# A change to a kernel

A Trainium2 kernel in raw Bass for eight cores. Each change is traced through the code before it is run; then its result is given, and at the end why.

## The reference

~~~python
import math
import jax, jax.numpy as jnp
from jax import lax
import numpy as np
D_MODEL = 1024
BATCH = 8
SEQ = 2048
DEPTH = 2
F32 = jnp.float32
EPS = 1e-6
N_SUB = 3
D_FF = ((8 * D_MODEL // 3 + 127) // 128) * 128
FFN_RES_WEIGHT = 0.5
D_MIX = D_MODEL
POOL_WINDOWS = (2, 4, 8, 16)
N_POOL = len(POOL_WINDOWS)
POOL_WIDTH = D_MIX // 2
POOL_GD = POOL_WIDTH // N_POOL
SGU_WIDTH = D_MIX // 2
SGU_HEADS = 4
SGU_HD = SGU_WIDTH // SGU_HEADS
CHUNK = 128
SSM_WIDTH = D_MIX
SSM_GROUP = 16
SSM_GROUPS = SSM_WIDTH // SSM_GROUP
SSM_STATE = 64
DT_MIN = 1e-3
DT_MAX = 1e-1
N_EVEN = (DEPTH + 1) // 2
N_ODD = DEPTH // 2
kernel_name = 'hybrid_pool_sgu_s5_macaron_adaln'
def rmsnorm(x, g):
    xf = x.astype(F32)
    y = xf * lax.rsqrt(jnp.mean(xf * xf, axis=-1, keepdims=True) + EPS)
    return (y * g.astype(F32)).astype(x.dtype)
def sublayer(x, fn, mod_k, g_pre, g_post, res_weight):
    shift, scale, gate = mod_k[:, 0, None, :], mod_k[:, 1, None, :], mod_k[:, 2, None, :]
    h = rmsnorm(x, g_pre) * (1.0 + scale) + shift
    y = rmsnorm(fn(h), g_post)
    return x + res_weight * gate * y
def swiglu(h, w_in, w_out):
    a, b = jnp.split(h @ w_in, 2, axis=-1)
    return (jax.nn.silu(a) * b) @ w_out
def pool_mixer(a, w_group, ch_scale):
    s_len = a.shape[1]
    cs = jnp.cumsum(a.astype(F32), axis=1)
    pos = jnp.arange(1, s_len + 1, dtype=F32)[None, :, None]
    diffs = []
    for g, w in enumerate(POOL_WINDOWS):
        sl = slice(g * POOL_GD, (g + 1) * POOL_GD)
        c_g = cs[..., sl]
        lagged = jnp.pad(c_g, ((0, 0), (w, 0), (0, 0)))[:, :s_len]
        mean = (c_g - lagged) / jnp.minimum(pos, float(w))
        diffs.append(mean - a[..., sl].astype(F32))
    d = jnp.stack(diffs, axis=2).astype(a.dtype)
    y = jnp.einsum('bsgi,gio->bsgo', d, w_group)
    return y.reshape(a.shape) * ch_scale
def sgu_mixer(z, ln_g, ln_b, w_s, b_s):
    u, v = jnp.split(z, 2, axis=-1)
    bsz, s_len, _ = u.shape
    vf = v.astype(F32).reshape(bsz, s_len, SGU_HEADS, SGU_HD)
    mu = jnp.mean(vf, axis=-1, keepdims=True)
    var = jnp.mean(jnp.square(vf - mu), axis=-1, keepdims=True)
    vn = ((vf - mu) * lax.rsqrt(var + EPS)).reshape(bsz, s_len, SGU_WIDTH) * ln_g + ln_b
    vn = vn.astype(u.dtype).reshape(bsz, s_len // CHUNK, CHUNK, SGU_HEADS, SGU_HD)
    causal = jnp.tril(jnp.ones((CHUNK, CHUNK), dtype=bool))
    w = jnp.where(causal[None], w_s, 0.0)
    s = jnp.einsum('hts,bcshd->bcthd', w, vn) + b_s.T[None, None, :, :, None]
    return u * s.reshape(bsz, s_len, SGU_WIDTH)
def s5_mixer(u, lam_re, lam_im, b_re, b_im, c_re, c_im, d_skip, log_dt, w_glu):
    bsz, s_len, _ = u.shape
    lam = lax.complex(lam_re.astype(F32), lam_im.astype(F32))
    dt = jnp.exp(log_dt.astype(F32))[:, None]
    lam_bar = jnp.exp(lam * dt)
    bmat = lax.complex(b_re.astype(F32), b_im.astype(F32))
    b_bar = ((lam_bar - 1.0) / lam)[..., None] * bmat
    cmat = lax.complex(c_re.astype(F32), c_im.astype(F32))
    uf = u.astype(F32)
    ug = uf.reshape(bsz, s_len, SSM_GROUPS, SSM_GROUP).astype(jnp.complex64)
    bu = jnp.einsum('gpn,bsgn->bsgp', b_bar, ug)
    a_seq = jnp.broadcast_to(lam_bar, (1, s_len) + lam_bar.shape)
    def combine(left, right):
        a_l, x_l = left
        a_r, x_r = right
        return a_r * a_l, a_r * x_l + x_r
    _, states = lax.associative_scan(combine, (a_seq, bu), axis=1)
    y = jnp.einsum('gnp,bsgp->bsgn', cmat, states).real.reshape(bsz, s_len, SSM_WIDTH)
    y = y + d_skip.astype(F32) * uf
    g = jax.nn.gelu(y).astype(u.dtype)
    a, b = jnp.split(g @ w_glu, 2, axis=-1)
    return a * jax.nn.sigmoid(b)
def setup_inputs(seed: int = 0) -> dict:
    key = jax.random.key(seed)
    ks = iter(jax.random.split(key, 32))
    def nrm(shape, scale):
        return jax.random.normal(next(ks), shape, F32) * scale
    D = D_MODEL
    x = nrm((BATCH, SEQ, D), 1.0)
    c = nrm((BATCH, D), 1.0)
    ada_w = nrm((DEPTH, D, N_SUB * 3 * D), 0.5 * D ** -0.5)
    ada_b = nrm((DEPTH, N_SUB * 3 * D), 0.02)
    norm_pre = 1.0 + nrm((DEPTH, N_SUB, D), 0.02)
    norm_post = 1.0 + nrm((DEPTH, N_SUB, D), 0.02)
    ffn_w_in = nrm((DEPTH, 2, D, 2 * D_FF), D ** -0.5)
    ffn_w_out = nrm((DEPTH, 2, D_FF, D), D_FF ** -0.5)
    ab_w_in = nrm((N_EVEN, D, POOL_WIDTH + 2 * SGU_WIDTH), D ** -0.5)
    pool_w = nrm((N_EVEN, N_POOL, POOL_GD, POOL_GD), POOL_GD ** -0.5)
    pool_scale = 1.0 + nrm((N_EVEN, POOL_WIDTH), 0.1)
    sgu_ln_g = 1.0 + nrm((N_EVEN, SGU_WIDTH), 0.02)
    sgu_ln_b = nrm((N_EVEN, SGU_WIDTH), 0.02)
    sgu_w = nrm((N_EVEN, SGU_HEADS, CHUNK, CHUNK), 0.5 * CHUNK ** -0.5)
    sgu_b = 1.0 + nrm((N_EVEN, SGU_HEADS, CHUNK), 0.02)
    ab_w_out = nrm((N_EVEN, POOL_WIDTH + SGU_WIDTH, D), (POOL_WIDTH + SGU_WIDTH) ** -0.5)
    ssm_w_in = nrm((N_ODD, D, SSM_WIDTH), D ** -0.5)
    n_idx = jnp.arange(SSM_STATE, dtype=F32)
    ssm_lam_re = -0.5 + nrm((N_ODD, SSM_GROUPS, SSM_STATE), 0.01)
    ssm_lam_im = jnp.pi * n_idx + nrm((N_ODD, SSM_GROUPS, SSM_STATE), 0.01)
    ssm_b_re = nrm((N_ODD, SSM_GROUPS, SSM_STATE, SSM_GROUP), (2 * SSM_GROUP) ** -0.5)
    ssm_b_im = nrm((N_ODD, SSM_GROUPS, SSM_STATE, SSM_GROUP), (2 * SSM_GROUP) ** -0.5)
    ssm_c_re = nrm((N_ODD, SSM_GROUPS, SSM_GROUP, SSM_STATE), SSM_STATE ** -0.5)
    ssm_c_im = nrm((N_ODD, SSM_GROUPS, SSM_GROUP, SSM_STATE), SSM_STATE ** -0.5)
    ssm_d = nrm((N_ODD, SSM_WIDTH), 1.0)
    ssm_log_dt = jax.random.uniform(next(ks), (N_ODD, SSM_GROUPS), F32,
                                    math.log(DT_MIN), math.log(DT_MAX))
    ssm_w_glu = nrm((N_ODD, SSM_WIDTH, 2 * D), SSM_WIDTH ** -0.5)
    return {'x': x, 'c': c, 'ada_w': ada_w, 'ada_b': ada_b,
            'norm_pre': norm_pre, 'norm_post': norm_post,
            'ffn_w_in': ffn_w_in, 'ffn_w_out': ffn_w_out,
            'ab_w_in': ab_w_in, 'pool_w': pool_w, 'pool_scale': pool_scale,
            'sgu_ln_g': sgu_ln_g, 'sgu_ln_b': sgu_ln_b, 'sgu_w': sgu_w, 'sgu_b': sgu_b,
            'ab_w_out': ab_w_out, 'ssm_w_in': ssm_w_in,
            'ssm_lam_re': ssm_lam_re, 'ssm_lam_im': ssm_lam_im,
            'ssm_b_re': ssm_b_re, 'ssm_b_im': ssm_b_im,
            'ssm_c_re': ssm_c_re, 'ssm_c_im': ssm_c_im,
            'ssm_d': ssm_d, 'ssm_log_dt': ssm_log_dt, 'ssm_w_glu': ssm_w_glu}
def reference(x, c, ada_w, ada_b, norm_pre, norm_post, ffn_w_in, ffn_w_out,
              ab_w_in, pool_w, pool_scale, sgu_ln_g, sgu_ln_b, sgu_w, sgu_b, ab_w_out,
              ssm_w_in, ssm_lam_re, ssm_lam_im, ssm_b_re, ssm_b_im, ssm_c_re, ssm_c_im,
              ssm_d, ssm_log_dt, ssm_w_glu):
    cond = jax.nn.silu(c)
    for l in range(DEPTH):
        mod = (cond @ ada_w[l] + ada_b[l]).reshape(-1, N_SUB, 3, D_MODEL)
        i = l // 2
        x = sublayer(x, lambda h: swiglu(h, ffn_w_in[l, 0], ffn_w_out[l, 0]),
                     mod[:, 0], norm_pre[l, 0], norm_post[l, 0], FFN_RES_WEIGHT)
        if l % 2 == 0:
            def mix(h):
                z = h @ ab_w_in[i]
                y_a = pool_mixer(z[..., :POOL_WIDTH], pool_w[i], pool_scale[i])
                y_b = sgu_mixer(jax.nn.gelu(z[..., POOL_WIDTH:]), sgu_ln_g[i], sgu_ln_b[i],
                                sgu_w[i], sgu_b[i])
                return jnp.concatenate([y_a, y_b], axis=-1) @ ab_w_out[i]
        else:
            def mix(h):
                return s5_mixer(h @ ssm_w_in[i], ssm_lam_re[i], ssm_lam_im[i],
                                ssm_b_re[i], ssm_b_im[i], ssm_c_re[i], ssm_c_im[i],
                                ssm_d[i], ssm_log_dt[i], ssm_w_glu[i])
        x = sublayer(x, mix, mod[:, 1], norm_pre[l, 1], norm_post[l, 1], 1.0)
        x = sublayer(x, lambda h: swiglu(h, ffn_w_in[l, 1], ffn_w_out[l, 1]),
                     mod[:, 2], norm_pre[l, 2], norm_post[l, 2], FFN_RES_WEIGHT)
    return x
~~~

## The kernel

This version passes the check below. Parts that the changes do not touch are left out, as marked.

~~~python
import contextlib
import numpy as np
import concourse.bass as bass
import concourse.mybir as mybir
from concourse.bass_utils import run_bass_kernel_spmd
F32 = mybir.dt.float32
BF16 = mybir.dt.bfloat16
AF = mybir.ActivationFunctionType
ALU = mybir.AluOpType
D = 1024
S = 2048
HS = 1024
DFF = 2816
NM = 22
EPS = 1e-6
ENGS = ("pe", "act", "dve", "pool", "sp")
ORDER = [(0, 0, 0.5), (0, 1, 1.0), (0, 2, 0.5), (1, 0, 0.5), (1, 1, 1.0), (1, 2, 0.5)]
GRAN = 256
SLACK = 700.0
TABLE_SET = {AF.Silu: "silu", AF.Sin: "silu", AF.Ln: "nle", AF.Exp: "nle", AF.Gelu_apprx_tanh: "gelu", AF.Sigmoid: "sig"}
def heap_push(h, item):
    h.append(item)
# ... lines 23 to 44 left out
    def __init__(self, ap, key, n, space, f32, far=False):
        self.ap, self.key, self.n, self.space, self.f32, self.far = ap, key, n, space, f32, far
class Prog:
    def __init__(self, nc):
        self.nc = nc
        self.ops = []
# ... lines 51 to 54 left out
    def granules(self, keys):
        out = []
        for name, lo, hi in keys:
            out.extend((name, g) for g in range(lo // GRAN, (hi + GRAN - 1) // GRAN))
        return out
    def op(self, eng, fn, reads=(), writes=(), chan=None, cost=100.0, cls=1, fset=None, nbytes=0, batch=None, tgt=0.0, after=(), slack=SLACK):
        i = len(self.ops)
        deps = set(after)
# ... lines 63 to 106 left out
        ops = self.ops
# ... lines 108 to 170 left out
    def emit(self, final_wait_eng="sp"):
        nc = self.nc
        ops = [self.ops[i] for i in self.seq]
# ... lines 174 to 211 left out
        with contextlib.ExitStack() as st:
            esem = {e: st.enter_context(nc.semaphore("s_" + e)) for e in ENGS}
            csem = {c: st.enter_context(nc.semaphore("c_%d" % i)) for i, c in enumerate(total)}
# ... lines 215 to 239 left out
class Sb:
    def __init__(self, handle, name, nbytes):
        self.name, self.nbytes = name, nbytes
        self.h = {True: handle, False: handle.bitcast(BF16)}
    def view(self, off, dims, f32, p0, np_):
        sz = 4 if f32 else 2
        if off % sz:
            raise ValueError("alignment")
        w = self.nbytes // sz
        e = off // sz
        lo = e + sum(min(0, s * (c - 1)) for s, c in dims)
        hi = e + sum(max(0, s * (c - 1)) for s, c in dims) + 1
        if lo < 0 or hi > w:
            raise ValueError("%s: %d to %d of %d" % (self.name, lo, hi, w))
        ap = bass.AP(self.h[f32], p0 * w + e, [[w, np_]] + [list(d) for d in dims])
        n = 1
        for _, c in dims:
            n *= c
        return View(ap, (self.name, lo * sz, hi * sz), n, "sb", f32, abs(dims[-1][0]) * sz >= 32)
    def f(self, off, dims, p0=0, np_=128):
        return self.view(off, dims, True, p0, np_)
    def b(self, off, dims, p0=0, np_=128):
        return self.view(off, dims, False, p0, np_)
def build():
    nc = bass.Bass("TRN2", target_bir_lowering=False)
    def din(name, shape):
        return nc.dram_tensor(name, list(shape), F32, kind="ExternalInput").ap()
# ... lines 267 to 274 left out
    d_abp = din("abp_r", [2, 128, 2048])
    d_abu = din("abu_r", [2, 128, 2048])
    d_abv = din("abv_r", [2, 128, 2048])
# ... lines 278 to 297 left out
    Ud = [nc.dram_tensor("Ud_scr%d" % p, [8192, 128], BF16, kind="Internal").ap() for p in range(2)]
    Yd = [nc.dram_tensor("Yd_scr%d" % p, [8192, 128], BF16, kind="Internal").ap() for p in range(2)]
    Td = nc.dram_tensor("Td_scr", [128, 8192], BF16, kind="Internal").ap()
    Kd = nc.dram_tensor("Kd_scr", [16, 64 * 240], BF16, kind="Internal").ap()
    Bd = nc.dram_tensor("Bd_scr", [128, 8192], BF16, kind="Internal").ap()
    Cd = nc.dram_tensor("Cd_scr", [128, 8192], BF16, kind="Internal").ap()
    Xs = [nc.dram_tensor("Xs_scr%d" % p, [1024, 1024], F32, kind="Internal").ap() for p in range(2)]
    Ad = nc.dram_tensor("Ad_scr", [128, 672], F32, kind="Internal").ap()
    d_out = nc.dram_tensor("outT", [D, S], F32, kind="ExternalOutput").ap()
    st = contextlib.ExitStack()
    with st:
        def sb(name, nbytes):
            return Sb(st.enter_context(nc.sbuf_tensor(name, [128, nbytes // 4], F32)), name, nbytes)
        NRING = 5
        X = sb("xT_sb", 65536)
        U = sb("Ureg", 45056)
        Y = sb("Yreg", 32768)
        H = [sb("HA", 16384), sb("HB", 16384)]
        RING = sb("ring", NRING * 4096)
        SQ = sb("sqt", 2048)
        RS = sb("rstd", 8192)
        COND = sb("cond", 2048)
        CST = sb("consts", 3840)
        ps_t = st.enter_context(nc.psum_tensor("ps", [128, 4096], F32))
        ps_h = {True: ps_t, False: ps_t.bitcast(BF16)}
        def PS(bank, col=0, dims=((1, 512),), f32=True, p0=0, np_=128):
            w = 4096 if f32 else 8192
            per = w // 8
            ap = bass.AP(ps_h[f32], p0 * w + bank * per + col, [[w, np_]] + [list(d) for d in dims])
            n = 1
            for _, c in dims:
                n *= c
            hi = col + sum(s * (c - 1) for s, c in dims)
            return View(ap, ("ps", bank * GRAN, (bank + hi // per + 1) * GRAN), n, "ps", f32)
        P = Prog(nc)
        def keys(*views):
            return [v.key for v in views if isinstance(v, View)]
        def raw(v):
            return v.ap if isinstance(v, View) else v
        def rw(outs, ins):
            r = keys(*ins)
            return r, keys(*outs) + [k for k in r if k[0] == "ps"]
        def mm(o, l, r, start=True, stop=True, cls=0, after=(), slack=SLACK):
            P.op("pe", lambda e: e.matmul(o.ap, l.ap, r.ap, start=start, stop=stop), reads=keys(l, r), writes=keys(o),
                 cost=max(0.8 * l.n, r.n / 2.4 + 2.2) * (4 if r.f32 else 1), cls=cls, after=after, slack=slack)
        def tr(o, i, ident, cls=-1):
            P.op("pe", lambda e: e.transpose(o.ap, i.ap, ident.ap), reads=keys(i, ident), writes=keys(o), cost=120.0, cls=cls, slack=2500.0)
        def act(o, i, func, bias=0.0, scale=1.0, cls=1, after=()):
            r, w = rw([o], [i, bias, scale])
            c = 186.0 + 0.833 * i.n + (93.0 if isinstance(bias, View) else 0) + (93.0 if isinstance(scale, View) else 0)
            if i.far or o.far:
                c += 0.85 * i.n
            P.op("act", lambda e: e.activation(out=o.ap, in_=i.ap, func=func, bias=raw(bias), scale=raw(scale)),
                 reads=r, writes=w, cost=c, cls=cls, fset=TABLE_SET.get(func), after=after)
        def tt(o, a, b, op, cls=1):
            r, w = rw([o], [a, b])
            P.op("dve", lambda e: e.tensor_tensor(out=o.ap, in0=a.ap, in1=b.ap, op=op), reads=r, writes=w,
                 cost=(a.n * (1.75 if o.far else 1.0) + 151) / 0.96, cls=cls)
        def stt(o, a, s, b, op0, op1, cls=1):
            r, w = rw([o], [a, s, b])
            P.op("dve", lambda e: e.scalar_tensor_tensor(out=o.ap, in0=a.ap, scalar=raw(s), in1=b.ap, op0=op0, op1=op1),
                 reads=r, writes=w, cost=(a.n + 200) / 0.96, cls=cls)
        def ts(o, a, s1, s2, op0, op1=None, cls=1):
            r, w = rw([o], [a, s1, s2])
            if op1 is None:
                fn = lambda e: e.tensor_scalar(out=o.ap, in0=a.ap, scalar1=raw(s1), scalar2=None, op0=op0)
            else:
                fn = lambda e: e.tensor_scalar(out=o.ap, in0=a.ap, scalar1=raw(s1), scalar2=raw(s2), op0=op0, op1=op1)
            P.op("dve", fn, reads=r, writes=w, cost=(a.n / 2 + 151) / 0.96, cls=cls)
        def plus(o, a, b):
            P.op("pool", lambda e: e.tensor_tensor(out=o.ap, in0=a.ap, in1=b.ap, op=ALU.add), reads=keys(a, b), writes=keys(o),
                 cost=250.0 + 2.2 * a.n)
        def cp(o, a, cls=1):
            r, w = rw([o], [a])
            P.op("dve", lambda e: e.tensor_copy(out=o.ap, in_=a.ap), reads=r, writes=w, cost=(a.n / 2 + 151) / 0.96, cls=cls)
        def ms(o, val, cls=1):
            P.op("dve", lambda e: e.memset(o.ap, val), writes=keys(o), cost=(o.n + 100) / 0.96, cls=cls)
        def dma(q, o, i, chan, batch, nbytes, reads=(), writes=(), cls=1, tgt=0.0, after=()):
            P.op(q, lambda e: e.dma_start(out=raw(o), in_=raw(i)), reads=list(reads) + keys(i), writes=list(writes) + keys(o),
                 chan=chan, batch=batch, cost=530.0 if q == "pool" else 400.0, nbytes=nbytes, cls=cls, tgt=tgt, after=after)
# ... lines 378 to 392 left out
        ident = CST.b(o_ident, [[1, 128]])
        def own(v, nm, i, n):
            v.key = (nm, i * GRAN, (i + n) * GRAN)
            return v
        def modc(s, i, n=1):
            v = CST.f(o_mod + (s * 24 + i) * 4, [[1, n]])
            return own(v, "mod0", i, n) if s == 0 else v
        def gsc(s, k, n=1):
            v = CST.f(o_gs + (s * 8 + k) * 4, [[1, n]])
            return own(v, "gs0", k, n) if s == 0 else v
        coefc = lambda s, k, n=1: CST.f(o_coef + (s * 8 + k) * 4, [[1, n]])
        x_at = lambda k, t, n=512: X.f((t // HS) * 32768 + k * 4096 + (t % HS) * 4, [[1, n]])
        h_at = lambda p, k, t, n=512: H[p].b(k * 2048 + t * 2, [[1, n]])
        y_at = lambda k, nn, n=512, yb=None: (yb or Y).f(k * 4096 + nn * 2048, [[1, n]])
        u_at = lambda m, nn: U.b(m * 2048 + nn * 1024, [[1, 512]])
        ring_n = [0]
        batch_n = [0]
        def bat():
            batch_n[0] += 1
            return batch_n[0]
        def ring_load(src, n, f32=False, after=()):
            if f32:
                s = NRING - 1
            else:
                s = ring_n[0] % (NRING - 1)
                ring_n[0] += 1
            v = (RING.f if f32 else RING.b)(s * 4096, [[1, n]])
            dma("sp" if f32 else "pool", v, src, ("ring", s, f32), bat(), 128 * n * 4, after=after)
            return s
        rb = lambda s, off, n=128: RING.b(s * 4096 + off * 2, [[1, n]])
# ... lines 423 to 425 left out
        dma("sp", ctmp, d_c, "cond", b0, 524288)
        def load_x(n, after=()):
            b = bat()
            for k in range(8):
                dma("sp", x_at(k, n * 512), d_x[k * 128:(k + 1) * 128, n * 512:(n + 1) * 512], "x%d" % n, b, 262144, after=after)
# ... lines 431 to 448 left out
        bs = bat()
        for o_, src, n in ((o_adab, d_adab, 144), (o_npre, d_npre, 48), (o_npost, d_npost, 48), (o_inv, d_invfix, 16),
                           (o_psc, d_pscale, 4), (o_lng, d_lng, 4), (o_lnb, d_lnb, 4)):
# ... lines 452 to 473 left out
        mod_acc = [0.0]
        def mod_feed(rate):
            mod_acc[0] += rate
            while mod_queue and (mod_acc[0] >= 1.0 or mod_queue[0][1] in ("a", "b")):
                s_, mt = mod_queue.pop(0)
                if mt == "a":
                    mod_fin(s_, 0)
                elif mt == "b":
                    mod_fin(s_, 1)
                else:
                    l, sub, _ = ORDER[s_]
                    slot = ring_load(d_ada[l, sub * 24 + mt], 1024, f32=True)
                    mod_tile(s_, mt, RING.f(slot * 4096, [[1, 1024]]))
                    mod_acc[0] -= 1.0
        def mod_need(s_, part):
            while (s_, part) in mod_queue:
                mod_acc[0] = max(mod_acc[0], 0.0)
                mod_feed(1.0)
        sq_n = [0]
        PRE_CHAIN = ()
        POST_CHAIN = ((0, 0), (0, 1), (2, 0), (2, 1), (3, 0), (3, 1), (5, 1))
        def stat_to(chain, i, acc, n=512):
            if chain and i == 0:
                return acc
            sq_n[0] += 1
            return SQ.b((sq_n[0] % 2) * 1024, [[1, n]])
        def stat(chain, i, bank, acc, q, slack=SLACK, after=()):
            if not chain or i >= 6:
                if chain and i == 6:
                    plus(q, acc, q)
                mm(bank, ones, q, start=(i == (6 if chain else 0)), stop=(i == 7), cls=-1, slack=slack if not chain or slack > SLACK else 4000.0, after=after)
            elif i > 0:
                plus(acc, acc, q)
        def pre_norm(s, p, yb=None):
            mod_need(s, "a")
            for nn in range(2):
                pre_stats(s, p, nn)
            for nn in range(2):
                pre_rstd(nn)
            for nn in range(2):
                pre_h(s, p, nn, yb)
        def pre_stats(s, p, nn, slot=None, after=()):
            chain = (s, p) in PRE_CHAIN
            acc = RS.f(4096, [[1, 512]])
            for k in range(8):
                q = acc if chain and k == 0 else (RS.b(6144 + (k % 2) * 1024, [[1, 512]]) if slot is None else slot(k))
                act(q, x_at(k, p * HS + nn * 512), AF.Square, after=after)
                stat(chain, k, PS(6 + nn), acc, q, after=after)
        def pre_rstd(nn):
            r = RS.f(4096 + nn * 2048, [[1, 512]])
            act(r, PS(6 + nn), AF.Ln, bias=EPS)
            act(r, r, AF.Exp, scale=-0.5, cls=-2)
        def pre_h(s, p, nn, yb=None):
            r = RS.f(4096 + nn * 2048, [[1, 512]])
            for k in range(8):
                tt(y_at(k, nn, yb=yb), x_at(k, p * HS + nn * 512), r, ALU.mult)
                act(h_at(p, k, nn * 512), y_at(k, nn, yb=yb), AF.Identity, bias=modc(s, k), scale=gsc(s, k))
        def post_norm(s, p, perm=False, store=False, yb=None, blocks=((0, 512, 0), (512, 512, 1))):
            mod_need(s, "b")
            r2 = {}
            for t, n, bk in blocks:
                r2[t] = RS.f(t * 4, [[1, n]])
                act(r2[t], PS(4 + bk, 0, [[1, n]]), AF.Ln, bias=EPS)
                act(r2[t], r2[t], AF.Exp, scale=-0.5, cls=-2)
            for t, n, bk in blocks:
                for k in range(8):
                    y = (yb or Y).f(k * 4096 + t * 4, [[1, n]])
                    stt(y, y, coefc(s, k), r2[t], ALU.mult, ALU.mult)
                    if perm:
                        xv = X.f(p * 32768 + k * 4096 + t // 128 * 4, [[1, 4], [8, 128]])
                        tt(xv, xv, (yb or Y).f(k * 4096 + t * 4, [[128, 4], [1, 128]]), ALU.add)
                    else:
                        xv = x_at(k, p * HS + t, n)
                        tt(xv, xv, y, ALU.add)
                    if store:
                        dma("sp", d_out[k * 128:(k + 1) * 128, p * HS + t:p * HS + t + n], xv, ("out", p), 0, 512 * n,
                            writes=[("out", (k * 8 + p * 4 + t // 256) * GRAN, (k * 8 + p * 4 + (t + n) // 256) * GRAN)])
        def evac(bank, j, nn, chain=False, yb=None, on_act=False):
            y = y_at(j, nn, yb=yb)
            act(y, PS(bank), AF.Copy, cls=0)
            acc = RS.f(nn * 2048, [[1, 512]])
            q = stat_to(chain, j, acc)
            if on_act:
                act(q, PS(bank), AF.Square, cls=0)
            else:
                tt(q, PS(bank), y, ALU.mult, cls=0)
            stat(chain, j, PS(4 + nn), acc, q)
        last = [None]
        def win(s, p, feed, lo=0, hi=NM):
            l, sub, _ = ORDER[s]
            f = 0 if sub == 0 else 1
            if s == 0 and p == 0 and lo == 0:
                slots = [ring_load(d_win[l, f, m], 2048, after=[ada_dma[(9, 12, 14, 15)[m]]]) for m in range(4)]
                for i in range(8):
                    nn, m = i // 4, i % 4
                    pa = (i % 2) * 2
                    if i == 3:
                        pre_stats(0, 0, 1, slot=lambda k: U.b(36864 + k * 1024, [[1, 512]]), after=[last[0], mark[1] - 1])
                        pre_rstd(1)
                        pre_h(0, 0, 1)
                    for which, bank in ((0, pa), (1, pa + 1)):
                        for k in range(8):
                            mm(PS(bank), rb(slots[m], k * 256 + which * 128), h_at(p, k, nn * 512), start=(k == 0), stop=(k == 7))
                    last[0] = len(P.ops) - 1
                    act(u_at(m, nn), PS(pa), AF.Silu, cls=0)
                    tt(u_at(m, nn), PS(pa + 1), u_at(m, nn), ALU.mult, cls=0)
                    mark.append(len(P.ops) - 1)
                    if nn:
                        mod_feed(feed)
                return
            for m in range(lo, hi):
                slot = ring_load(d_win[l, f, m], 2048)
                for nn in range(2):
                    pa, pb = nn * 2, nn * 2 + 1
                    for which, bank in ((0, pa), (1, pb)):
                        for k in range(8):
                            mm(PS(bank), rb(slot, k * 256 + which * 128), h_at(p, k, nn * 512), start=(k == 0), stop=(k == 7))
                    act(u_at(m, nn), PS(pa), AF.Silu, cls=0)
                    tt(u_at(m, nn), PS(pb), u_at(m, nn), ALU.mult, cls=0)
                mod_feed(feed)
        def wout(s, p, feed, each=None):
            l, sub, _ = ORDER[s]
            f = 0 if sub == 0 else 1
            for j in range(8):
                base = (j % 2) * 2
                for half in range(2):
                    slot = ring_load(d_wout[l, f, j, :, half * 1408:(half + 1) * 1408], 1408)
                    for nn in range(2):
                        for kk in range(11):
                            m = half * 11 + kk
                            mm(PS(base + nn), rb(slot, kk * 128), u_at(m, nn), start=(m == 0), stop=(m == NM - 1))
                for nn in range(2):
                    evac(base + nn, j, nn, (s, p) in POST_CHAIN)
                if each is not None:
                    each(j, [len(P.ops) - 2])
                mod_feed(feed)
        place = lambda i: (H[0], i * 2816) if i < 5 else (X, (i - 5) * 2816)
        def load_last(i, after):
            buf, off = place(i)
            dma("pool", buf.b(off, [[1, 1408]]), d_wout[1, 1, i // 2, :, i % 2 * 1408:(i % 2 + 1) * 1408], ("wl", i), bat(), 720896, after=after)
        def wout_last(s, p):
            cnt = 0
# ... lines 616 to 632 left out
        PI = float(np.pi)
        def s5_setup():
            b1 = bat()
            so = {}
            off = [0]
            def alloc(nm, nbytes):
                so[nm] = off[0]
                off[0] += (nbytes + 255) // 256 * 256
# ... lines 641 to 655 left out
            HB = H[1]
# ... lines 657 to 663 left out
            def t_(o, a, b, op):
                tt(o, a, b, op, **ce)
# ... lines 666 to 777 left out
        HA, HB_ = H[0], H[1]
        M_V = [(X, 0), (Y, 0)]
        M_YC = [(X, 16384), (HA, 0)]
        M_W = [(HB_, 0), (U, 32768)]
        M_C = [(HB_, 8192), (U, 40704)]
        M_BN = [(HB_, 12288), (U, 32768 + 6912)]
        def at(m, p, off, dims, f32=False):
            r, o = m[p]
            return (r.f if f32 else r.b)(o + off, dims)
        yc = lambda p, k, t, n=512: at(M_YC, p, k * 2048 + t * 2, [[1, n]])
        poolw = lambda p, g: at(M_C, p, 3072 + g * 256, [[1, 128]])
        wm = lambda p, hd: at(M_C, p, 2048 + hd * 256, [[1, 128]])
        vhat = lambda p, tc, hd: at(M_V, p, tc * 1024 + hd * 256, [[1, 128]])
        def mixer0_prep():
            b = bat()
            sg, bs, tri = X.f(16384, [[1, 512]]), X.f(18432, [[1, 512]]), X.f(20480, [[1, 128]])
            dma("sp", sg, d_sguw, "m0", b, 262144)
            dma("sp", bs, d_bsb, "m0", b, 262144)
            dma("sp", tri, d_tri, "m0", b, 65536)
            dma("pool", at(M_C, 0, 3072, [[1, 512]]), d_poolw, "poolw", bat(), 262144)
            tt(at(M_C, 0, 2048, [[128, 4], [1, 128]]), X.f(16384, [[128, 4], [1, 128]]), X.f(20480, [[0, 4], [1, 128]]), ALU.mult)
            mm(PS(7), ones, at(M_C, 0, 2048, [[1, 512]]), cls=-1)
            lb = CST.f(o_ln, [[1, 4]])
            ts(lb, CST.f(o_lnb, [[1, 4]]), 1024.0, None, ALU.mult)
            for hd in range(4):
                stt(at(M_C, 0, hd * 512, [[1, 128]], True), PS(7, hd * 128, [[1, 128]]), CST.f(o_ln + hd * 4, [[1, 1]]),
                    X.f(18432 + hd * 512, [[1, 128]]), ALU.mult, ALU.add)
            for g in range(4):
                ms(halo(g), 0.0)
        def mixer0_copy():
            dma("sp", at(M_C, 1, 0, [[1, 1024]], True), at(M_C, 0, 0, [[1, 1024]], True), "m0c", bat(), 524288)
        v_slots = [None]
        def abin_v(p, tcs, tail=True):
            if tcs[0] == 0:
                v_slots[0] = [ring_load(d_abv[i], 2048) for i in range(2)]
            slots = v_slots[0]
            for tc in tcs:
                bank = tc % 4
                for k in range(8):
                    mm(PS(bank), h_at(p, k, tc * 128, 128), RING.b(slots[k // 4] * 4096 + (k % 4) * 1024, [[1, 512]]), start=(k == 0), stop=(k == 7))
                act(at(M_V, p, tc * 2048, [[1, 512]], True), PS(bank), AF.Gelu_apprx_tanh, cls=0)
                for hd in range(4):
                    v = at(M_V, p, tc * 2048 + hd * 512, [[1, 128]], True)
                    bn = at(M_BN, p, (tc * 4 + hd) * 24, [[1, 6]], True)
                    P.op("dve", lambda e, v=v, bn=bn: e.bn_stats(out=bn.ap, in_=v.ap), reads=keys(v), writes=keys(bn), cost=292.0)
        def v_norm(p):
            st = lambda i: at(M_BN, p, i * 4, [[6, 32]], True)
            mu, rs = CST.f(o_mv, [[1, 32]]), CST.f(o_ln, [[1, 32]])
            d = CST.f(o_mv + 128, [[1, 32]])
            tt(mu, st(1), st(4), ALU.add)
            tt(d, st(1), st(4), ALU.subtract)
            tt(rs, st(2), st(5), ALU.add)
            tt(d, d, d, ALU.mult)
            stt(rs, d, 32.0, rs, ALU.mult, ALU.add)
            act(rs, rs, AF.Ln, scale=1.0 / 128.0, bias=EPS)
            act(rs, rs, AF.Exp, scale=-0.5, cls=-2)
            stt(mu, mu, -0.5, rs, ALU.mult, ALU.mult)
            for tc in range(8):
                for hd in range(4):
                    i = tc * 4 + hd
                    act(vhat(p, tc, hd), at(M_V, p, tc * 2048 + hd * 512, [[1, 128]], True), AF.Identity,
                        bias=CST.f(o_mv + i * 4, [[1, 1]]), scale=CST.f(o_ln + i * 4, [[1, 1]]))
        p_slot = [None]
        def pool_mm(p, g, nn, dst):
            if nn == 0 and g % 2 == 0:
                p_slot[0] = ring_load(d_abp[g // 2], 2048)
            bank = (g % 2) * 2 + nn
            for k in range(8):
                mm(PS(bank), rb(p_slot[0], k * 256 + (g % 2) * 128), h_at(p, k, nn * 512), start=(k == 0), stop=(k == 7))
            act(dst, PS(bank), AF.Copy, cls=0)
        def pool_out(p, g, nn, cur, a, fix=False):
            w = (2, 4, 8, 16)[g]
            d = lambda n: at(M_W, p, 6912 if p == 0 else 4608, [[1, n]])
            stt(d(512), cur(0, 512), 1.0 / w, a(0, 512), ALU.mult, ALU.subtract)
            if fix:
                f = cur(0, w - 1)
                tt(f, f, CST.f(o_inv, [[1, w - 1]]), ALU.mult)
                tt(d(w - 1), f, a(0, w - 1), ALU.subtract)
            mm(PS(6 + nn), poolw(p, g), d(512), cls=-1)
            act(yc(p, g, nn * 512), PS(6 + nn), AF.Identity, scale=pscale(g), cls=0)
        def pool0(g):
            w = (2, 4, 8, 16)[g]
            buf = lambda b, t, n: at(M_W, 0, b * 2304 + 64 + t * 4, [[1, n]], True)
            for nn in range(2):
                cp(buf(0, -16, 16), halo(g), cls=0)
                pool_mm(0, g, nn, buf(0, 0, 512))
                cp(halo(g), buf(0, 496, 16), cls=0)
                cur, lo = 0, -16
                for i, sh in enumerate((1, 2, 4, 8)):
                    if sh >= w:
                        break
                    lo += sh
                    nx = 1 + i % 2
                    tt(buf(nx, lo, 512 - lo), buf(cur, lo, 512 - lo), buf(cur, lo - sh, 512 - lo), ALU.add)
                    cur = nx
                pool_out(0, g, nn, lambda t, n: buf(cur, t, n), lambda t, n: buf(0, t, n), fix=(nn == 0))
        def pool1(g):
            w = (2, 4, 8, 16)[g]
            buf = lambda b, t, n: at(M_W, 1, b * 2304 + 64 + t * 4, [[1, n]], True)
            edge = lambda t, n: CST.f(o_bn + 64 + t * 4, [[1, n]])
            for nn in range(2):
                a = lambda t, n: Y.f(16384 + g * 4096 + nn * 2048 + t * 4, [[1, n]])
                cur = None
                for i, sh in enumerate((1, 2, 4, 8)):
                    if sh >= w:
                        break
                    nx = i % 2
                    lo = -16 + 2 * sh - 1
                    if i == 0 and nn == 0:
                        cp(edge(-16, 16), halo(g))
                        cp(edge(0, 1), a(0, 1))
                        tt(buf(0, -15, 16), edge(-15, 16), edge(-16, 16), ALU.add)
                        tt(buf(0, 1, 511), a(1, 511), a(0, 511), ALU.add)
                    elif i == 0:
                        tt(buf(0, -15, 527), a(-15, 527), a(-16, 527), ALU.add)
                    else:
                        tt(buf(nx, lo, 512 - lo), buf(cur, lo, 512 - lo), buf(cur, lo - sh, 512 - lo), ALU.add)
                    cur = nx
                pool_out(1, g, nn, lambda t, n: buf(cur, t, n), a)
        def abin_u(p, gs):
            for g in gs:
                if g % 2 == 0:
                    p_slot[0] = ring_load(d_abu[g // 2], 2048)
                for nn in range(2):
                    bank = (g % 2) * 2 + nn
                    for k in range(8):
                        mm(PS(bank), rb(p_slot[0], k * 256 + (g % 2) * 128), h_at(p, k, nn * 512), start=(k == 0), stop=(k == 7))
                    act(yc(p, 4 + g, nn * 512), PS(bank), AF.Gelu_apprx_tanh, cls=0)
        def sgu(p, hds=range(4)):
            for hd in hds:
                for nn in range(2):
                    bank = 6 + nn
                    for q in range(4):
                        mm(PS(bank, q * 128, [[1, 128]]), vhat(p, nn * 4 + q, hd), wm(p, hd), cls=-1)
                    stt(PS(bank, 0, [[128, 4], [1, 128]]), PS(bank, 0, [[128, 4], [1, 128]]), lng(hd),
                        at(M_C, p, hd * 512, [[0, 4], [1, 128]], True), ALU.mult, ALU.add)
                    o = yc(p, 4 + hd, nn * 512)
                    tt(o, PS(bank), o, ALU.mult)
        a_slot = [None]
        def about(p, yb, js=range(8)):
            for j in js:
                if j % 2 == 0:
                    a_slot[0] = ring_load(d_about[j // 2], 2048)
                base = (j % 2) * 2
                for nn in range(2):
                    for k in range(8):
                        mm(PS(base + nn), rb(a_slot[0], k * 256 + (j % 2) * 128), yc(p, k, nn * 512), start=(k == 0), stop=(k == 7))
                    evac(base + nn, j, nn, yb=yb, on_act=True)
        o_T, o_B, o_C, o_At = 0, 4096, 8192, 12288
        o_tmp, o_xb, o_u8 = 16384, 20480, 24576
        def ssm_in(p):
            R, base, slots = (Y, 0, 8) if p == 0 else (U, 32768, 5)
            uv = Ud[p].rearrange("(m j q) c -> m q j c", j=8, q=128)
            for mt in range(8):
                if mt % 2 == 0:
                    slot = ring_load(d_ssmin[mt // 2], 2048)
                us = base + (mt % slots) * 2048
                for nn in range(2):
                    bank = (mt % 2) * 2 + nn
                    for k in range(8):
                        mm(PS(bank), rb(slot, k * 256 + (mt % 2) * 128), h_at(p, k, nn * 512), start=(k == 0), stop=(k == 7))
                    act(R.b(us + nn * 128, [[128, 8], [1, 64]]), PS(bank, 0, [[1, 8], [8, 64]]), AF.Copy, cls=0)
                dma("sp", uv[mt], R.b(us, [[128, 8], [1, 128]]), ("ud", mt), bat(), 262144,
                    writes=[("Ud%d" % p, mt * GRAN, (mt + 1) * GRAN)])
        spill_b = [None]
        def spill(p, ks=range(8), after=()):
            if ks[0] == 0:
                spill_b[0] = bat()
            b = spill_b[0]
            for k in ks:
                dma("sp", Xs[p][k * 128:(k + 1) * 128, :], X.f(p * 32768 + k * 4096, [[1, 1024]]), "spill", b, 524288, after=after,
                    writes=[("Xs", (p * 8 + k) * GRAN, (p * 8 + k + 1) * GRAN)])
        def reload(p, ks=range(8), after=()):
            for k in ks:
                dma("sp", X.f(p * 32768 + k * 4096, [[1, 1024]]), Xs[p][k * 128:(k + 1) * 128, :], ("rel", k), bat(), 524288, after=after,
                    reads=[("Xs", (p * 8 + k) * GRAN, (p * 8 + k + 1) * GRAN)])
        def s5(p):
            HT = H[p]
# ... lines 956 to 976 left out
            def scan(blk):
                xo = (blk % 2) * 8192
                def aw(lev, w, n):
# ... lines 980 to 982 left out
                    return HT.f(o, [[0, n], [32, 2], [1, 8]])
                def step(lev, dst, src, srcs, n):
                    t1 = X.f(o_tmp, [[16, n], [8, 2], [1, 8]])
                    t2 = X.f(o_tmp + 2048, [[16, n], [8, 2], [1, 8]])
# ... lines 987 to 992 left out
                xw = lambda c, st_, n: X.f(xo + c * 64 + 32, [[16 * st_, n], [-8, 2], [1, 8]])
                def level(lev, dst, src, n):
                    d2 = 2 << lev
                    for lo in range(0, n, 32):
# ... lines 997 to 1037 left out
        def load_g(p):
            gv = Yd[p].rearrange("(m j q) c -> m q j c", j=8, q=128)
            for k in range(8):
                dma("sp", H[0].b(k * 2048, [[128, 8], [1, 128]]), gv[k], ("g", k), bat(), 262144,
                    reads=[("Yd%d" % p, k * GRAN, (k + 1) * GRAN)])
        def glu(yb, each=None, chain=False):
            for j2 in range(8):
                slot = ring_load(d_glu[j2], 2048)
# ... lines 1046 to 1066 left out
        pre_norm(0, 1)
        win(0, 0, 0.5, 4, NM)
        wout(0, 0, 1.0)
        post_norm(0, 0)
        pre_norm(1, 0)
        for m in range(NM):
            win(0, 1, 1.0 if m < 12 else 0.5, m, m + 1)
            if 12 <= m < 20:
                spill(0, [m - 12], [len(P.ops) - 1])
        mixer0_prep()
        between = [lambda: abin_v(0, range(0, 4)), lambda: abin_v(0, range(4, 8)), lambda: (v_norm(0), abin_u(0, (0, 1))), lambda: (abin_u(0, (2, 3)), pool0(0)),
                   lambda: (pool0(1), sgu(0, (0, 1))), lambda: (pool0(2), sgu(0, (2, 3))), lambda: pool0(3), lambda: None]
        wout(0, 1, 1.0, lambda j, a: between[j]())
        mixer0_copy()
        post_norm(0, 1)
        pre_norm(1, 1)
        about(0, U)
        reload(0)
        abin_v(1, range(8))
        post_norm(1, 0, yb=U)
        abin_u(1, range(4))
        for g in range(4):
            for nn in range(2):
                pool_mm(1, g, nn, Y.f(16384 + g * 4096 + nn * 2048, [[1, 512]]))
        H.reverse()
        pre_norm(2, 0, yb=U)
        v_norm(1)
        for m in range(NM):
            win(2, 0, 1.0, m, m + 1)
            if m < 4:
                pool1(m)
                sgu(1, (m,))
            if m == 6:
                about(1, None)
                post_norm(1, 1)
                pre_norm(2, 1)
        wout(2, 0, 0.6)
        win(2, 1, 1.0)
        post_norm(2, 0)
        pre_norm(3, 0)
        wout(2, 1, 0.6)
        win(3, 0, 1.0)
        post_norm(2, 1)
        pre_norm(3, 1)
# ... lines 1111 to 1133 left out
        glu(X, chain=True)
        post_norm(4, 1, perm=True, yb=X)
        pre_norm(5, 1, yb=X)
# ... lines 1137 to 1192 left out
_NC_CACHE = {}
# ... lines 1194 to 1210 left out
~~~

## The check

Each version is built for the chip and then run in the instruction-level simulator with its race detector on. The run must end, and the outputs must be finite and agree with the reference within bounds. A version can fail by a data race, a semaphore race, a deadlock, NaN or inf, wrong values, a read of memory that it has not written, or a refusal by the build. The simulator fills memory that was never written with NaN and refuses most reads of bytes that still belong to an earlier tile. The race detector takes semaphore waits and drains, with what follows from them, as order. Queue order serves between TensorE's matmuls and transposes, except in the row-tile case below; on another engine it does not order a compute instruction's write after an earlier compute instruction's read, whatever the distance. It also counts as data races, when nothing orders them, two engines on one PSUM bank and 32-partition quadrant, reads included; two matmuls from different row tiles of one tiling mode into one bank and quadrant; and two Pool instructions in which different Q7 cores both read or both write the same 16 partitions, the cores being counted from each operand's start partition. A wait on an engine's compute instruction covers its earlier compute instructions. Most reads of SBUF or PSUM bytes last written under another tensor's name are refused, padding included.

## Change 1, to the kernel above

~~~diff
--- before.py
+++ after.py
@@ -504,6 +504,7 @@
                 mm(bank, ones, q, start=(i == (6 if chain else 0)), stop=(i == 7), cls=-1, slack=slack if not chain or slack > SLACK else 4000.0, after=after)
             elif i > 0:
                 plus(acc, acc, q)
+        ncls = [1]
         def pre_norm(s, p, yb=None):
             mod_need(s, "a")
             for nn in range(2):
@@ -517,7 +518,7 @@
             acc = RS.f(4096, [[1, 512]])
             for k in range(8):
                 q = acc if chain and k == 0 else (RS.b(6144 + (k % 2) * 1024, [[1, 512]]) if slot is None else slot(k))
-                act(q, x_at(k, p * HS + nn * 512), AF.Square, after=after)
+                act(q, x_at(k, p * HS + nn * 512), AF.Square, after=after, cls=ncls[0])
                 stat(chain, k, PS(6 + nn), acc, q, after=after)
         def pre_rstd(nn):
             r = RS.f(4096 + nn * 2048, [[1, 512]])
@@ -526,8 +527,8 @@
         def pre_h(s, p, nn, yb=None):
             r = RS.f(4096 + nn * 2048, [[1, 512]])
             for k in range(8):
-                tt(y_at(k, nn, yb=yb), x_at(k, p * HS + nn * 512), r, ALU.mult)
-                act(h_at(p, k, nn * 512), y_at(k, nn, yb=yb), AF.Identity, bias=modc(s, k), scale=gsc(s, k))
+                tt(y_at(k, nn, yb=yb), x_at(k, p * HS + nn * 512), r, ALU.mult, cls=ncls[0])
+                act(h_at(p, k, nn * 512), y_at(k, nn, yb=yb), AF.Identity, bias=modc(s, k), scale=gsc(s, k), cls=ncls[0])
         def post_norm(s, p, perm=False, store=False, yb=None, blocks=((0, 512, 0), (512, 512, 1))):
             mod_need(s, "b")
             r2 = {}
@@ -538,13 +539,13 @@
             for t, n, bk in blocks:
                 for k in range(8):
                     y = (yb or Y).f(k * 4096 + t * 4, [[1, n]])
-                    stt(y, y, coefc(s, k), r2[t], ALU.mult, ALU.mult)
+                    stt(y, y, coefc(s, k), r2[t], ALU.mult, ALU.mult, cls=ncls[0])
                     if perm:
                         xv = X.f(p * 32768 + k * 4096 + t // 128 * 4, [[1, 4], [8, 128]])
                         tt(xv, xv, (yb or Y).f(k * 4096 + t * 4, [[128, 4], [1, 128]]), ALU.add)
                     else:
                         xv = x_at(k, p * HS + t, n)
-                        tt(xv, xv, y, ALU.add)
+                        tt(xv, xv, y, ALU.add, cls=ncls[0])
                     if store:
                         dma("sp", d_out[k * 128:(k + 1) * 128, p * HS + t:p * HS + t + n], xv, ("out", p), 0, 512 * n,
                             writes=[("out", (k * 8 + p * 4 + t // 256) * GRAN, (k * 8 + p * 4 + (t + n) // 256) * GRAN)])
@@ -591,7 +592,7 @@
                     act(u_at(m, nn), PS(pa), AF.Silu, cls=0)
                     tt(u_at(m, nn), PS(pb), u_at(m, nn), ALU.mult, cls=0)
                 mod_feed(feed)
-        def wout(s, p, feed, each=None):
+        def wout(s, p, feed, each=None, mid=None):
             l, sub, _ = ORDER[s]
             f = 0 if sub == 0 else 1
             for j in range(8):
@@ -602,10 +603,14 @@
                         for kk in range(11):
                             m = half * 11 + kk
                             mm(PS(base + nn), rb(slot, kk * 128), u_at(m, nn), start=(m == 0), stop=(m == NM - 1))
+                    if mid is not None and half == 0:
+                        mid(j * 2, 2 - base)
                 for nn in range(2):
                     evac(base + nn, j, nn, (s, p) in POST_CHAIN)
                 if each is not None:
                     each(j, [len(P.ops) - 2])
+                if mid is not None:
+                    mid(j * 2 + 1, base)
                 mod_feed(feed)
         place = lambda i: (H[0], i * 2816) if i < 5 else (X, (i - 5) * 2816)
         def load_last(i, after):
@@ -790,31 +795,43 @@
         vhat = lambda p, tc, hd: at(M_V, p, tc * 1024 + hd * 256, [[1, 128]])
         def mixer0_prep():
             b = bat()
-            sg, bs, tri = X.f(16384, [[1, 512]]), X.f(18432, [[1, 512]]), X.f(20480, [[1, 128]])
+            sg, bs, tri = X.f(24576, [[1, 512]]), X.f(26624, [[1, 512]]), X.f(28672, [[1, 128]])
             dma("sp", sg, d_sguw, "m0", b, 262144)
             dma("sp", bs, d_bsb, "m0", b, 262144)
             dma("sp", tri, d_tri, "m0", b, 65536)
             dma("pool", at(M_C, 0, 3072, [[1, 512]]), d_poolw, "poolw", bat(), 262144)
-            tt(at(M_C, 0, 2048, [[128, 4], [1, 128]]), X.f(16384, [[128, 4], [1, 128]]), X.f(20480, [[0, 4], [1, 128]]), ALU.mult)
+            tt(at(M_C, 0, 2048, [[128, 4], [1, 128]]), X.f(24576, [[128, 4], [1, 128]]), X.f(28672, [[0, 4], [1, 128]]), ALU.mult)
             mm(PS(7), ones, at(M_C, 0, 2048, [[1, 512]]), cls=-1)
             lb = CST.f(o_ln, [[1, 4]])
             ts(lb, CST.f(o_lnb, [[1, 4]]), 1024.0, None, ALU.mult)
             for hd in range(4):
                 stt(at(M_C, 0, hd * 512, [[1, 128]], True), PS(7, hd * 128, [[1, 128]]), CST.f(o_ln + hd * 4, [[1, 1]]),
-                    X.f(18432 + hd * 512, [[1, 128]]), ALU.mult, ALU.add)
+                    X.f(26624 + hd * 512, [[1, 128]]), ALU.mult, ALU.add)
             for g in range(4):
                 ms(halo(g), 0.0)
         def mixer0_copy():
             dma("sp", at(M_C, 1, 0, [[1, 1024]], True), at(M_C, 0, 0, [[1, 1024]], True), "m0c", bat(), 524288)
-        v_slots = [None]
-        def abin_v(p, tcs, tail=True):
-            if tcs[0] == 0:
-                v_slots[0] = [ring_load(d_abv[i], 2048) for i in range(2)]
-            slots = v_slots[0]
+        own_w = {"v": (Y, 16384, d_abv), "p": (X, 16384, d_abp), "u": (Y, 24576, d_abu)}
+        pair = [0]
+        def mixer0_weights(nm, i):
+            r, o, src = own_w[nm]
+            dma("pool", r.b(o + i * 4096, [[1, 2048]]), src[i], ("mw", nm, i), bat(), 1048576)
+        m_slots = {}
+        def weights(p, nm, i, off, n):
+            if p == 0:
+                r, o, _ = own_w[nm]
+                return r.b(o + i * 4096 + off * 2, [[1, n]])
+            return rb(m_slots[nm, i], off, n)
+        def need(p, nm, i):
+            if p == 1 and (nm, i) not in m_slots:
+                m_slots[nm, i] = ring_load(own_w[nm][2][i], 2048)
+        def abin_v(p, tcs):
+            need(p, "v", 0)
+            need(p, "v", 1)
             for tc in tcs:
-                bank = tc % 4
+                bank = tc % 4 if p else pair[0] + tc % 2
                 for k in range(8):
-                    mm(PS(bank), h_at(p, k, tc * 128, 128), RING.b(slots[k // 4] * 4096 + (k % 4) * 1024, [[1, 512]]), start=(k == 0), stop=(k == 7))
+                    mm(PS(bank), h_at(p, k, tc * 128, 128), weights(p, "v", k // 4, (k % 4) * 512, 512), start=(k == 0), stop=(k == 7))
                 act(at(M_V, p, tc * 2048, [[1, 512]], True), PS(bank), AF.Gelu_apprx_tanh, cls=0)
                 for hd in range(4):
                     v = at(M_V, p, tc * 2048 + hd * 512, [[1, 128]], True)
@@ -837,13 +854,11 @@
                     i = tc * 4 + hd
                     act(vhat(p, tc, hd), at(M_V, p, tc * 2048 + hd * 512, [[1, 128]], True), AF.Identity,
                         bias=CST.f(o_mv + i * 4, [[1, 1]]), scale=CST.f(o_ln + i * 4, [[1, 1]]))
-        p_slot = [None]
         def pool_mm(p, g, nn, dst):
-            if nn == 0 and g % 2 == 0:
-                p_slot[0] = ring_load(d_abp[g // 2], 2048)
-            bank = (g % 2) * 2 + nn
+            need(p, "p", g // 2)
+            bank = (g % 2) * 2 + nn if p else pair[0] + nn
             for k in range(8):
-                mm(PS(bank), rb(p_slot[0], k * 256 + (g % 2) * 128), h_at(p, k, nn * 512), start=(k == 0), stop=(k == 7))
+                mm(PS(bank), weights(p, "p", g // 2, k * 256 + (g % 2) * 128, 128), h_at(p, k, nn * 512), start=(k == 0), stop=(k == 7))
             act(dst, PS(bank), AF.Copy, cls=0)
         def pool_out(p, g, nn, cur, a, fix=False):
             w = (2, 4, 8, 16)[g]
@@ -855,10 +870,10 @@
                 tt(d(w - 1), f, a(0, w - 1), ALU.subtract)
             mm(PS(6 + nn), poolw(p, g), d(512), cls=-1)
             act(yc(p, g, nn * 512), PS(6 + nn), AF.Identity, scale=pscale(g), cls=0)
-        def pool0(g):
+        def pool0(g, nns):
             w = (2, 4, 8, 16)[g]
             buf = lambda b, t, n: at(M_W, 0, b * 2304 + 64 + t * 4, [[1, n]], True)
-            for nn in range(2):
+            for nn in nns:
                 cp(buf(0, -16, 16), halo(g), cls=0)
                 pool_mm(0, g, nn, buf(0, 0, 512))
                 cp(halo(g), buf(0, 496, 16), cls=0)
@@ -896,12 +911,11 @@
                 pool_out(1, g, nn, lambda t, n: buf(cur, t, n), a)
         def abin_u(p, gs):
             for g in gs:
-                if g % 2 == 0:
-                    p_slot[0] = ring_load(d_abu[g // 2], 2048)
+                need(p, "u", g // 2)
                 for nn in range(2):
-                    bank = (g % 2) * 2 + nn
+                    bank = (g % 2) * 2 + nn if p else pair[0] + nn
                     for k in range(8):
-                        mm(PS(bank), rb(p_slot[0], k * 256 + (g % 2) * 128), h_at(p, k, nn * 512), start=(k == 0), stop=(k == 7))
+                        mm(PS(bank), weights(p, "u", g // 2, k * 256 + (g % 2) * 128, 128), h_at(p, k, nn * 512), start=(k == 0), stop=(k == 7))
                     act(yc(p, 4 + g, nn * 512), PS(bank), AF.Gelu_apprx_tanh, cls=0)
         def sgu(p, hds=range(4)):
             for hd in hds:
@@ -914,8 +928,8 @@
                     o = yc(p, 4 + hd, nn * 512)
                     tt(o, PS(bank), o, ALU.mult)
         a_slot = [None]
-        def about(p, yb, js=range(8)):
-            for j in js:
+        def about(p, yb, feed):
+            for j in range(8):
                 if j % 2 == 0:
                     a_slot[0] = ring_load(d_about[j // 2], 2048)
                 base = (j % 2) * 2
@@ -923,6 +937,7 @@
                     for k in range(8):
                         mm(PS(base + nn), rb(a_slot[0], k * 256 + (j % 2) * 128), yc(p, k, nn * 512), start=(k == 0), stop=(k == 7))
                     evac(base + nn, j, nn, yb=yb, on_act=True)
+                mod_feed(feed)
         o_T, o_B, o_C, o_At = 0, 4096, 8192, 12288
         o_tmp, o_xb, o_u8 = 16384, 20480, 24576
         def ssm_in(p):
@@ -1070,18 +1085,30 @@
         post_norm(0, 0)
         pre_norm(1, 0)
         for m in range(NM):
-            win(0, 1, 1.0 if m < 12 else 0.5, m, m + 1)
-            if 12 <= m < 20:
-                spill(0, [m - 12], [len(P.ops) - 1])
+            win(0, 1, 1.0 if m < 5 else 0.25, m, m + 1)
+            if 8 <= m < 16:
+                spill(0, [m - 8], [len(P.ops) - 1])
+            if m in (12, 14):
+                mixer0_weights("v", m // 2 - 6)
+            if m in (17, 19):
+                mixer0_weights("u", (m - 17) // 2)
         mixer0_prep()
-        between = [lambda: abin_v(0, range(0, 4)), lambda: abin_v(0, range(4, 8)), lambda: (v_norm(0), abin_u(0, (0, 1))), lambda: (abin_u(0, (2, 3)), pool0(0)),
-                   lambda: (pool0(1), sgu(0, (0, 1))), lambda: (pool0(2), sgu(0, (2, 3))), lambda: pool0(3), lambda: None]
-        wout(0, 1, 1.0, lambda j, a: between[j]())
+        between = [lambda: (mixer0_weights("p", 0), abin_v(0, (0, 1))), lambda: (mixer0_weights("p", 1), abin_v(0, (2, 3))), lambda: abin_v(0, (4, 5)), lambda: (abin_v(0, (6, 7)), v_norm(0)),
+                   lambda: pool0(0, (0,)), lambda: (pool0(0, (1,)), abin_u(0, (0,))), lambda: pool0(1, (0,)), lambda: (pool0(1, (1,)), abin_u(0, (1,))),
+                   lambda: pool0(2, (0,)), lambda: (pool0(2, (1,)), abin_u(0, (2,))), lambda: (pool0(3, (0,)), sgu(0, (0,))),
+                   lambda: (pool0(3, (1,)), abin_u(0, (3,))), lambda: sgu(0, (1,)), lambda: sgu(0, (2, 3)), lambda: None, lambda: None]
+        def mid(i, base):
+            pair[0] = base
+            between[i]()
+        wout(0, 1, 1.5, mid=mid)
         mixer0_copy()
+        ncls[0] = 0
         post_norm(0, 1)
         pre_norm(1, 1)
-        about(0, U)
-        reload(0)
+        ncls[0] = 1
+        reload(0, range(4))
+        about(0, U, 1.0)
+        reload(0, range(4, 8))
         abin_v(1, range(8))
         post_norm(1, 0, yb=U)
         abin_u(1, range(4))
@@ -1093,11 +1120,11 @@
         v_norm(1)
         for m in range(NM):
             win(2, 0, 1.0, m, m + 1)
-            if m < 4:
-                pool1(m)
-                sgu(1, (m,))
-            if m == 6:
-                about(1, None)
+            if m < 8 and m % 2 == 0:
+                pool1(m // 2)
+                sgu(1, (m // 2,))
+            if m == 10:
+                about(1, None, 0.0)
                 post_norm(1, 1)
                 pre_norm(2, 1)
         wout(2, 0, 0.6)
~~~

### Trace

1. Hunks, in order.
 - `ncls` lets `pre_stats`, `pre_h` and `post_norm` ops carry a changeable priority class; no addresses change.
 - `wout` gains `mid`, called after half 0 with `2 - base` and after the evacuations with `base`; banks 0 to 3.
 - `mixer0_prep` moves its scratch from X 16384/18432/20480 to X 24576/26624/28672.
 - `own_w` and `mixer0_weights` put the p=0 mixer weights at Y 16384 (v), X 16384 (p) and Y 24576 (u), two blocks of 4096 bytes each. `weights`/`need` use the ring only for p=1.
 - `abin_v`, `pool_mm` and `abin_u` take banks from `pair[0]` for p=0.
 - `pool0` takes `nns`; `about` takes a `feed`.
 - The main sequence changes: spills at m 8 to 15, weight loads at m 12, 14, 17, 19, sixteen `between` pieces, a split `reload`, `pool1` at m 0, 2, 4, 6 and `about(1)` at m 10.

2. `ncls`. It is set to 0 around `post_norm(0, 1)` and `pre_norm(1, 1)`, then back to 1. `cls=ncls[0]` is evaluated at each call, so no late binding occurs. The reads and writes given to `P.op` stay the same. `schedule` and the body of `op` are partly left out; the printed arguments show only a priority. Nothing in data flow changes.

3. Banks in `mid`. For j=0, base=0: half 0 leaves groups open in banks 0 and 1, and `mid(0, 2)` uses 2 and 3. After `evac(0)` and `evac(1)`, `mid(1, 0)` uses 0 and 1. For j=1, base=2: `mid(2, 0)` uses 0 and 1 while 2 and 3 are open, then `mid(3, 2)` follows their evacuation. For j=7, base=2, `mid(14, 0)` and `mid(15, 2)` are empty. `abin_v` uses `pair[0] + tc % 2`, the other matmuls `pair[0] + nn`, both within the pair. No open group is cleared; the statistics sit in 4 and 5, `pool_out` and `sgu` in 6 and 7. `mod_tile` is left out, so whether it uses a bank is not judged.

4. Moved scratch. Does X 24576 to 29184 still hold residuals? `spill(0, [m - 8], ...)` writes k=6 (X 24576 to 28672) at m=14 and k=7 at m=15, before `mixer0_prep` after the loop. The overwriting DMAs declare the same X bytes that the spills read. The next writer is `abin_u` through `yc(0, 4, ...)` at X 24576, at piece 5, long after the prep reads. All use the name X; closed by the keys of those views.

5. v and u weights in Y. v0 and v1 occupy Y 16384 to 24576, u0 and u1 Y 24576 to 32768. `evac(base + nn, j, ...)` writes `y_at(j, nn)`, Y j*4096 + nn*2048, so j=4 is the first to touch 16384, j=6 touches 24576 and j=7 touches 28672. v is last read in piece 3, at the end of j=1. u0 is read in pieces 5 and 7, u1 in 9 and 11; piece 11 ends j=5. Every u read precedes the evacuation of j=6. Earlier Y users, `post_norm(0, 0)` and `pre_norm(1, 0)`, precede the loads in program order and declare Y. This placement holds.

6. p weights in X. The load is `dma("pool", r.b(o + i * 4096, [[1, 2048]]), ...)` with r=X, o=16384. Block 0 covers X 16384 to 20480 and block 1 covers 20480 to 24576. They are loaded once, in pieces 0 and 1. Spills of k=4 and k=5 (m=12, 13) are already recorded, so the residual is safe. A GpSimd queue DMA may cast fp32 to bf16, as the Trainium skill's DMA page says, so the load is legal.
 Who else writes these bytes? `M_YC = [(X, 16384), (HA, 0)]` and `yc` adds k*2048 + t*2. Hence yc(0,0) is X 16384 to 18432, yc(0,1) is 18432 to 20480, and yc(0,2), yc(0,3) cover 20480 to 24576: exactly the two weight blocks. Does every read of a block come before the first such write?

7. Trips through `pool0`. Piece 4, `pool0(0, (0,))`: `pool_mm(0, 0, 0, ...)` reads `weights(p, "p", 0, k * 256, 128)`, byte starts 16384 + 512k, k=0 to 7. Then `pool_out` ends with `act(yc(p, g, nn * 512), PS(6 + nn), AF.Identity, ...)`: g=0, nn=0, 512 bf16 values at X 16384 to 17408.
 Piece 5, `pool0(0, (1,))`: the same read starts at 16384 for k=0 and 16896 for k=1. Both 256-byte slices now hold pooled output, not `abp_r` values. k=2 starts at 17408 and is intact. `need` does nothing, since `if p == 1 and ...` is false, and no second `mixer0_weights("p", 0)` exists. The group 0 projection for tokens 512 to 1023 therefore uses two wrong contraction blocks of eight.

8. Middle and last trips. Before piece 6, yc(0,0) fills 16384 to 18432, so group 1 reads wrong blocks k=0 to 3, starting at 16384 + 512k + 256. After piece 6, yc(0,1,0) fills 18432 to 19456, and piece 7 also has k=4 and 5 wrong. Block 1 repeats this: piece 8 writes 20480 to 21504 before piece 9 reads it, and group 3 in pieces 10 and 11 meets output of group 2, then its own. Could the scheduler run the matmuls first? The `mm` declares a read of the X key and the earlier `act` declares a write of the same granules; `op` is partly left out, but honoring program order gives the corrupted bytes, and every later `weights` read is meant to follow that write. The old code read this matrix from the ring, apart from `yc`.

9. Nature of the error. The overwriting values are finite bf16 activations, under the same tensor name X, so neither an unwritten read nor a foreign tensor read arises. Weights are of scale about 1/32, while a scaled pool output is far larger, so `cur` and the pooled difference change by much. The halo copied from `buf(0, 496, 16)` carries part of it into the next half. It then enters `about(0, U, 1.0)` as yc(0,0..3), half of the mixing input, and the residual of the first 1024 tokens.

10. Remaining pieces. V and vhat lie in X 0 to 16384, clear of p. `sgu` heads 0, 1, 2 and 3 run at pieces 10, 12 and 13, after `abin_u` at 5, 7, 9, 11. `reload(0, range(4))` writes X 0 to 16384, where only dead vhat remains; k=4 to 7 are reloaded after `about(0)` has read yc.

11. p=1. `need` loads v0 and v1, then u0, u1, then p0, p1, each consumed before its ring slot is taken again (four slots, rotated). `pool1(3)` ends at m=6, before `about(1)` writes Y at m=10. `win(2, 0)` has then reached u_at(10), U 20480 to 22528, below the mixer area at U 32768. `about(1, None, 0.0)` reads yc in HA before `pre_norm(2, 1)` rewrites HA. These hold.

12. Weighing. One certain fault remains: the p=0 pool weights share X 16384 to 24576 with the pool outputs, and the new per-half order still reads them after the outputs land. No race is needed, as ordering the accesses by their keys produces exactly this stale use. The forecast is finite outputs outside the bounds. The hidden scheduler and `mod_tile` leave only small doubt.

Verdict before the run: it gives wrong values (chance of passing: 3 in 100).

### Result

The version gave wrong values.

~~~text
output 0 (8, 2048, 1024): relative error 2.969e-01 (under 2e-2 is asked for); farthest at (2, 381, 572): 1.623433232307434 for -4.9850921630859375
~~~

## Trying a fix

Steps 6 to 8 found it. Error 2.969e-01 fits; farthest token 381 lies in `nn=0`, where groups 1 to 3 meet overwritten weights. The repair needs 8192 bytes untouched through piece 11; X 8192 to 16384 is free once `v_norm(0)` leaves only `vhat` below 8192.

~~~diff
--- before.py
+++ after.py
@@ -812,5 +812,5 @@
         def mixer0_copy():
             dma("sp", at(M_C, 1, 0, [[1, 1024]], True), at(M_C, 0, 0, [[1, 1024]], True), "m0c", bat(), 524288)
-        own_w = {"v": (Y, 16384, d_abv), "p": (X, 16384, d_abp), "u": (Y, 24576, d_abu)}
+        own_w = {"v": (Y, 16384, d_abv), "p": (X, 8192, d_abp), "u": (Y, 24576, d_abu)}
         pair = [0]
         def mixer0_weights(nm, i):
@@ -1094,5 +1094,5 @@
                 mixer0_weights("u", (m - 17) // 2)
         mixer0_prep()
-        between = [lambda: (mixer0_weights("p", 0), abin_v(0, (0, 1))), lambda: (mixer0_weights("p", 1), abin_v(0, (2, 3))), lambda: abin_v(0, (4, 5)), lambda: (abin_v(0, (6, 7)), v_norm(0)),
+        between = [lambda: abin_v(0, (0, 1)), lambda: abin_v(0, (2, 3)), lambda: abin_v(0, (4, 5)), lambda: (abin_v(0, (6, 7)), v_norm(0), mixer0_weights("p", 0), mixer0_weights("p", 1)),
                    lambda: pool0(0, (0,)), lambda: (pool0(0, (1,)), abin_u(0, (0,))), lambda: pool0(1, (0,)), lambda: (pool0(1, (1,)), abin_u(0, (1,))),
                    lambda: pool0(2, (0,)), lambda: (pool0(2, (1,)), abin_u(0, (2,))), lambda: (pool0(3, (0,)), sgu(0, (0,))),
~~~

The loads now follow the last reads of V in X 8192 to 16384, and their keys order them. `vhat` stays in X 0 to 8192, pool outputs begin at 16384, and `reload(0, range(4))` comes after piece 11, so both blocks survive. No space or channel is added. The risk is a second wrong value that the first hid, or the left-out scheduler and `mod_tile`; every other printed placement checks out. Chance of passing: 90 in 100.

The patched version passed the check.

The run confirms the new place and load time together, not on a chip; neither edit was tested alone. The patch cures the fault. It gives up loading the pool weights in pieces 0 and 1, beside the V projection. The cause's "groups 1 to 3" is false for `nn=0`: only groups 1 and 3 meet overwritten weights; piece 8 reads block 1 before `yc(0, 2)` lands. The forecast left the scheduler and `mod_tile` open.

## Why change 1 failed

The deciding rule comes from the code: bytes overwritten before their last read hold the new data, and keys that order each access only make that stale use certain. Before the change `ring_load(d_abp[g // 2], 2048)` kept these weights in RING, apart from `yc`. A chip following this recorded order would compute the same wrong projection (not run).

The trace in hindsight. The forecast before the first run was right. Steps 6 and 7 decided it: the same X bytes for weights and `yc`, then the first overwrite and the stale read. Step 8 recounts correctly: four blocks lost for group 1, six in its second half. Step 10 is false in "where only dead vhat remains": `vhat` fills X 0 to 8192, and 8192 to 16384 holds dead fp32 V, the space that the patched version uses. Step 9's claim that pool output is "far larger" than the weights was an estimate; the measured error shows a large effect without measuring that ratio. Step 8 leaned on the left-out `op` for program order, and the mismatch without a race report fits it. The left-out `mod_tile` raised no report.

To carry over. When weights move from a rotating ring into a fixed region of a shared buffer and are read over several pieces, list every view that maps onto those bytes and check that none of them writes a block between its load and its last read.
